# Start-up loads of the gate, up-projection and gain weights placed among the first operand splits, with every load pinned, and the key-row copy moved

A Trainium2 kernel in Tile, reviewed for correctness before it was run.

## The reference

~~~python
import jax, jax.numpy as jnp
from jax import lax
import numpy as np
D_MODEL = 1024
BATCH = 1
SEQ = 512
DEPTH = 1
CHUNK = 64
Q_BLOCK = 128
A_HEADS = 8
A_HEAD_DIM = 64
A_WIDTH = A_HEADS * A_HEAD_DIM
B_HEADS = 8
B_Q_RANK = 256
B_KV_RANK = 128
B_NOPE = 64
B_ROPE = 32
B_V_DIM = 64
B_WIDTH = B_HEADS * B_V_DIM
ROPE_BASE = 10000.0
FFN_HIDDEN = 2816
NORM_EPS = 1e-6
NEG_INF = -1e30
IN_SIZES = (A_WIDTH, A_WIDTH, A_WIDTH, A_HEADS, B_Q_RANK, B_KV_RANK, B_ROPE, D_MODEL, D_MODEL)
IN_WIDTH = 3 * A_WIDTH + A_HEADS + B_Q_RANK + B_KV_RANK + B_ROPE + 2 * D_MODEL
kernel_name = "hybrid_fox_mla_gated_block"
def rms_norm(x, g):
    xf = x.astype(jnp.float32)
    y = xf * lax.rsqrt(jnp.mean(xf * xf, axis=-1, keepdims=True) + NORM_EPS)
    return (y * g.astype(jnp.float32)).astype(x.dtype)
def rope_cos_sin(positions):
    half = B_ROPE // 2
    inv_freq = ROPE_BASE ** (-jnp.arange(half, dtype=jnp.float32) / half)
    ang = positions.astype(jnp.float32)[..., None] * inv_freq
    return jnp.cos(ang), jnp.sin(ang)
def apply_rope(x, cos, sin):
    xf = x.astype(jnp.float32)
    x1, x2 = jnp.split(xf, 2, axis=-1)
    out = jnp.concatenate([x1 * cos - x2 * sin, x2 * cos + x1 * sin], axis=-1)
    return out.astype(x.dtype)
def to_blocks(t):
    b, s = t.shape[0], t.shape[1]
    return t.reshape((b, s // Q_BLOCK, Q_BLOCK) + t.shape[2:]).swapaxes(0, 1)
def from_blocks(t):
    t = t.swapaxes(0, 1)
    return t.reshape((t.shape[0], t.shape[1] * t.shape[2]) + t.shape[3:])
def forgetting_attention(q, k, v, log_f):
    s_len = q.shape[1]
    nb = s_len // Q_BLOCK
    scale = A_HEAD_DIM ** -0.5
    c = jnp.cumsum(log_f, axis=1)
    c_keys = c.transpose(0, 2, 1)
    k_pos = jnp.arange(s_len)
    def one_block(args):
        i, q_i, c_i = args
        q_pos = i * Q_BLOCK + jnp.arange(Q_BLOCK)
        s = jnp.einsum('bqhd,bkhd->bhqk', q_i, k, preferred_element_type=jnp.float32) * scale
        bias = c_i.transpose(0, 2, 1)[..., :, None] - c_keys[..., None, :]
        mask = k_pos[None, :] <= q_pos[:, None]
        s = jnp.where(mask, s + bias, NEG_INF)
        p = jax.nn.softmax(s, axis=-1).astype(v.dtype)
        return jnp.einsum('bhqk,bkhd->bqhd', p, v)
    out = lax.map(one_block, (jnp.arange(nb), to_blocks(q), to_blocks(c)))
    return from_blocks(out)
def latent_attention(q_nope, q_rope, k_nope, k_rope, v):
    s_len = q_nope.shape[1]
    nb = s_len // Q_BLOCK
    scale = (B_NOPE + B_ROPE) ** -0.5
    k_chunk = jnp.arange(s_len) // CHUNK
    def one_block(args):
        i, qn, qr = args
        q_chunk = (i * Q_BLOCK + jnp.arange(Q_BLOCK)) // CHUNK
        s = (jnp.einsum('bqhd,bkhd->bhqk', qn, k_nope, preferred_element_type=jnp.float32)
             + jnp.einsum('bqhr,bkr->bhqk', qr, k_rope, preferred_element_type=jnp.float32))
        s = jnp.where(k_chunk[None, :] <= q_chunk[:, None], s * scale, NEG_INF)
        p = jax.nn.softmax(s, axis=-1).astype(v.dtype)
        return jnp.einsum('bhqk,bkhd->bqhd', p, v)
    out = lax.map(one_block, (jnp.arange(nb), to_blocks(q_nope), to_blocks(q_rope)))
    return from_blocks(out)
def hybrid_mixer(xn, cos, sin, w_in, b_forget, q_a_norm_g, w_q_up, kv_a_norm_g, w_kv_up,
                 w_branch_a, w_branch_b, b_gate, w_out):
    bsz, s_len, _ = xn.shape
    splits = [int(v) for v in np.cumsum(IN_SIZES)[:-1]]
    proj = xn @ w_in
    qa, ka, va, fa, cq, ckv, kr, ga, gb = jnp.split(proj, splits, axis=-1)
    qa = qa.reshape(bsz, s_len, A_HEADS, A_HEAD_DIM)
    ka = ka.reshape(bsz, s_len, A_HEADS, A_HEAD_DIM)
    va = va.reshape(bsz, s_len, A_HEADS, A_HEAD_DIM)
    log_f = jax.nn.log_sigmoid((fa + b_forget).astype(jnp.float32))
    ya = forgetting_attention(qa, ka, va, log_f).reshape(bsz, s_len, A_WIDTH)
    qb = (rms_norm(cq, q_a_norm_g) @ w_q_up).reshape(bsz, s_len, B_HEADS, B_NOPE + B_ROPE)
    q_nope, q_rope = qb[..., :B_NOPE], qb[..., B_NOPE:]
    q_rope = apply_rope(q_rope, cos[:, :, None, :], sin[:, :, None, :])
    kv = (rms_norm(ckv, kv_a_norm_g) @ w_kv_up).reshape(bsz, s_len, B_HEADS, B_NOPE + B_V_DIM)
    k_nope, vb = kv[..., :B_NOPE], kv[..., B_NOPE:]
    k_rope = apply_rope(kr, cos, sin)
    yb = latent_attention(q_nope, q_rope, k_nope, k_rope, vb).reshape(bsz, s_len, B_WIDTH)
    gate_a = jax.nn.sigmoid(ga + b_gate[:D_MODEL])
    gate_b = jax.nn.sigmoid(gb + b_gate[D_MODEL:])
    merged = gate_a * (ya @ w_branch_a) + gate_b * (yb @ w_branch_b)
    return merged @ w_out
def swiglu(xn, w_gate, w_up, w_down):
    return (jax.nn.silu(xn @ w_gate) * (xn @ w_up)) @ w_down
def setup_inputs(seed: int = 0) -> dict:
    key = jax.random.key(seed)
    ks = jax.random.split(key, 20)
    f32 = jnp.float32
    def w(k, shape, fan_in):
        return jax.random.normal(k, shape, f32) * (fan_in ** -0.5)
    def gain(k, shape):
        return 1.0 + 0.05 * jax.random.normal(k, shape, f32)
    x = jax.random.normal(ks[0], (BATCH, SEQ, D_MODEL), f32)
    offsets = jax.random.randint(ks[1], (BATCH, 1), 0, 100000, dtype=jnp.int32)
    positions = offsets + jnp.arange(SEQ, dtype=jnp.int32)[None, :]
    return {
        "x": x,
        "positions": positions,
        "norm_mix_g": gain(ks[2], (DEPTH, D_MODEL)),
        "w_in": w(ks[3], (DEPTH, D_MODEL, IN_WIDTH), D_MODEL),
        "b_forget": jax.random.uniform(ks[4], (DEPTH, A_HEADS), f32, 1.0, 5.0),
        "q_a_norm_g": gain(ks[5], (DEPTH, B_Q_RANK)),
        "w_q_up": w(ks[6], (DEPTH, B_Q_RANK, B_HEADS * (B_NOPE + B_ROPE)), B_Q_RANK),
        "kv_a_norm_g": gain(ks[7], (DEPTH, B_KV_RANK)),
        "w_kv_up": w(ks[8], (DEPTH, B_KV_RANK, B_HEADS * (B_NOPE + B_V_DIM)), B_KV_RANK),
        "w_branch_a": w(ks[9], (DEPTH, A_WIDTH, D_MODEL), A_WIDTH),
        "w_branch_b": w(ks[10], (DEPTH, B_WIDTH, D_MODEL), B_WIDTH),
        "b_gate": 0.02 * jax.random.normal(ks[11], (DEPTH, 2 * D_MODEL), f32),
        "w_out": w(ks[12], (DEPTH, D_MODEL, D_MODEL), D_MODEL),
        "norm_ffn_g": gain(ks[13], (DEPTH, D_MODEL)),
        "w_ffn_gate": w(ks[14], (DEPTH, D_MODEL, FFN_HIDDEN), D_MODEL),
        "w_ffn_up": w(ks[15], (DEPTH, D_MODEL, FFN_HIDDEN), D_MODEL),
        "w_ffn_down": w(ks[16], (DEPTH, FFN_HIDDEN, D_MODEL), FFN_HIDDEN),
        "norm_final_g": gain(ks[17], (D_MODEL,)),
    }
def reference(x, positions, norm_mix_g, w_in, b_forget, q_a_norm_g, w_q_up, kv_a_norm_g,
              w_kv_up, w_branch_a, w_branch_b, b_gate, w_out, norm_ffn_g, w_ffn_gate,
              w_ffn_up, w_ffn_down, norm_final_g):
    cos, sin = rope_cos_sin(positions)
    h = x
    for l in range(DEPTH):
        xn = rms_norm(h, norm_mix_g[l])
        h = h + hybrid_mixer(xn, cos, sin, w_in[l], b_forget[l], q_a_norm_g[l], w_q_up[l],
                             kv_a_norm_g[l], w_kv_up[l], w_branch_a[l], w_branch_b[l],
                             b_gate[l], w_out[l])
        hn = rms_norm(h, norm_ffn_g[l])
        h = h + swiglu(hn, w_ffn_gate[l], w_ffn_up[l], w_ffn_down[l])
    return rms_norm(h, norm_final_g)
_drawn_inputs = setup_inputs
def setup_inputs(seed=0):
    import zlib
    import numpy as np
    out = dict(_drawn_inputs(seed))
    spreads = {}
    factors = {'norm_mix_g': 3.092,
     'q_a_norm_g': 8.0,
     'kv_a_norm_g': 8.0,
     'b_gate': 8.0,
     'norm_ffn_g': 6.667}
    for name, (base, spread) in spreads.items():
        noise = np.random.default_rng([zlib.crc32(name.encode()), seed]).standard_normal(out[name].shape)
        drawn = base * np.exp(spread * noise) if base else spread * noise
        out[name] = __import__('jax').numpy.asarray(drawn.astype(out[name].dtype))
    for name, factor in factors.items():
        out[name] = (out[name] * factor).astype(out[name].dtype)
    return out
~~~

## The kernel before

This version passed the check below.

Parts that the change does not touch are left out, as marked.

~~~python
import math
from contextlib import ExitStack
import concourse.bass as bass
import concourse.tile as tile
from concourse import mybir
from concourse._compat import with_exitstack
F32 = mybir.dt.float32
F32R = mybir.dt.float32r
BF16 = mybir.dt.bfloat16
I32 = mybir.dt.int32
AF = mybir.ActivationFunctionType
ALU = mybir.AluOpType
AX = mybir.AxisListType
P = 128
D = 1024
S = 512
NT = S // P
KC = D // P
NH = 8
CHUNK = 64
HID = 2816
NHC = HID // P
EPS = 1e-6
NEG = -1e30
ROPE = 32
HALF = ROPE // 2
QR = 256
KVR = 128
NFA = 8
MISC0 = 3 * 512
MISCW = NFA + QR + KVR + ROPE
GATE0 = MISC0 + MISCW
SCALE_A = 64 ** -0.5
SCALE_B = 96 ** -0.5
RINT = 12582912.0
PTS = S - P
PTW = 3 * PTS + S
C_ID, C_MASK, C_INVF = 0, 128, 256
# ... lines 39 to 46 left out
def _frac_turn(unit):
    from fractions import Fraction
    pi = Fraction(314159265358979323846264338327950288419716939937510, 10 ** 50)
    t = Fraction(int(unit)) / (2 * pi)
    return float(t - round(t))
@with_exitstack
# ... lines 53 to 58 left out
):
# ... lines 60 to 66 left out
    big = ctx.enter_context(tc.tile_pool(name="big", bufs=1))
    ps = ctx.enter_context(tc.tile_pool(name="ps", bufs=1, space=bass.MemoryType.PSUM))
    def u8(shape, dtype, name):
        return big.tile(shape, dtype, name=name, tag="u8", bufs=17)
    def small(shape, name, dtype=F32, bufs=2):
        return big.tile(shape, dtype, name=name, tag=name, bufs=bufs)
    def tmp(shape, name, dtype=F32):
        return big.tile(shape, dtype, name=name, tag="p", bufs=4)
    def bank(tag, name):
        return ps.tile([P, 512], F32, name=name, tag=tag, bufs=3 if tag == "a" else 5)
    def split(hi, lo, src, scale=None):
        if scale is None:
            one = nc.scalar.copy(out=hi, in_=src)
            two = nc.vector.tensor_tensor(out=lo, in0=src, in1=hi.bitcast(F32), op=ALU.subtract)
        else:
# ... lines 82 to 84 left out
        if pin[1]:
            tc.keep_in_program_order(one)
            tc.keep_in_program_order(two)
    pin = [False, False]
    def matmul(*args, **kw):
        ins = nc.tensor.matmul(*args, **kw)
        if pin[0]:
            tc.keep_in_program_order(ins)
    def transpose128(*args):
        ins = nc.tensor.transpose(*args)
        if pin[0]:
            tc.keep_in_program_order(ins)
    def mm3(o, a, b, start, stop):
        matmul(o, lhsT=a[0], rhs=b[0], start=start, stop=False)
        matmul(o, lhsT=a[0], rhs=b[1], start=False, stop=False)
        matmul(o, lhsT=a[1], rhs=b[0], start=False, stop=stop)
    def weights(src, a, b, spare=False):
        raw = big.tile([P, a, b], F32, name="wraw", tag="wr", bufs=2)
        nc.sync.dma_start(out=raw, in_=src)
        return split_weights(raw, spare)
    def split_weights(raw, spare=False):
        a, b = raw.shape[1:]
        hi = big.tile([P, a, b], F32R, name="whi", tag="pt" if spare else "wh", bufs=4 if spare else 3)
        lo = big.tile([P, a, b], F32R, name="wlo", tag="pt" if spare else "wl", bufs=4 if spare else 3)
        split(hi, lo, raw)
        return hi, lo
    def keep(ins):
        if pin[1]:
            tc.keep_in_program_order(ins)
    def rsqrt(m, n, name, out=None):
        q = small([P, n], name + "_q")
        keep(nc.scalar.activation(out=q, in_=m, func=AF.Ln, scale=-1.0))
        keep(nc.scalar.activation(out=q, in_=q, func=AF.Exp, scale=-0.5))
        t = small([P, n], name + "_t")
        if n == 1:
            keep(nc.vector.scalar_tensor_tensor(out=t, in0=q, scalar=m, in1=q, op0=ALU.mult, op1=ALU.mult))
        else:
            keep(nc.vector.tensor_tensor(out=t, in0=m, in1=q, op=ALU.mult))
            keep(nc.vector.tensor_tensor(out=t, in0=t, in1=q, op=ALU.mult))
        r = small([P, n], name + "_r") if out is None else out
        keep(nc.vector.scalar_tensor_tensor(out=r, in0=t, scalar=3.0, in1=q, op0=ALU.add, op1=ALU.mult))
        return r
    def mean4(out, ss, width):
        keep(nc.vector.tensor_scalar(out=out, in0=ss, scalar1=-4.0 / width, scalar2=-4.0 * EPS, op0=ALU.mult, op1=ALU.add))
    def mean_rsqrt(parts, width, name, out=None):
        m = small([P, 1], name + "_m")
        mean4(m, parts[0], width)
        for p_ in parts[1:]:
            keep(nc.vector.scalar_tensor_tensor(out=m, in0=p_, scalar=-4.0 / width, in1=m, op0=ALU.mult, op1=ALU.add))
        return rsqrt(m, 1, name, out)
    nc.scalar.preload_act_table_set("natural_log_exp_and_others")
    gcol = small([P, KC], "gcol", bufs=1)
    nc.scalar.dma_start(out=gcol, in_=norm_mix_gT)
    mraw = [big.tile([P, 2, MISCW], F32, name="wraw", tag="wr", bufs=2)]
    nc.scalar.dma_start(out=mraw[0][:, 0, :], in_=w_in[0:P, MISC0:GATE0])
    posr = small([P, NT], "posr", I32, bufs=1)
    nc.gpsimd.dma_start(out=posr, in_=positions.rearrange("b (t p) -> p (b t)", p=P))
    rot = big.tile([P, 26, NT * HALF], F32, name="rot", tag="pt", bufs=4)
    def rv(i):
        return rot[:, i, :]
    invf = rv(20)[:, 0:HALF]
    nc.gpsimd.dma_start(out=invf, in_=cst[:, C_INVF:])
    c1 = big.tile([P, C_INVF], F32, name="c1", tag="c1", bufs=1)
    nc.gpsimd.dma_start(out=c1, in_=cst[:, 0:C_INVF])
    stage = big.tile([P, PTW], F32, name="stage", tag="pt", bufs=4)
    tri, krow = stage[:, 0:S], stage[:, S:2 * S]
    bgr = stage[0:16, 1152:1280]
    yfa = u8([P, 4, S], F32, "yfa")
    qrt = yfa[:, 0:2, :].rearrange("p a b -> p (a b)")
    qrow = yfa[96:100, 2, :]
    rbc = [yfa[:, 3, :]]
    krs = big.tile([P, S], F32R, name="krs", tag="krs", bufs=1)
    gm = u8([P, 512], F32, "gm")
    xr = [u8([P, 2, D], F32, f"xr{i}") for i in range(2)]
    sq = xr[1].rearrange("p t (h n) -> p (t h) n", h=2)
    xf = [u8([P, 4, S], F32, f"xf{i}") for i in range(2)]
    pinned = [False]
    def load(out, in_):
        ins = nc.sync.dma_start(out=out, in_=in_)
        if pinned[0]:
            tc.keep_in_program_order(ins)
    def load_xf(k):
        load(out=xf[k // 4][:, k % 4, :], in_=xT[k * P:(k + 1) * P, :])
    def load_rows(t):
        load(out=xr[t // 2][:, t % 2, :], in_=x2[t * P:(t + 1) * P, :])
    nc.gpsimd.dma_start(out=bgr, in_=b_gate.rearrange("o (m p) -> (o m) p", p=P))
    nc.gpsimd.dma_start(out=krow[96:100, :], in_=cst_rows[:, S:])
    nc.gpsimd.dma_start(out=qrow, in_=cst_rows[:, 0:S])
    mh = [u8([P, 4, MISCW], F32R, f"mhi{c}") for c in range(2)]
    ml = [u8([P, 4, MISCW], F32R, f"mlo{c}") for c in range(2)]
    def load_misc(c):
        if c == 0:
            load(out=mraw[0][:, 1, :], in_=w_in[P:2 * P, MISC0:GATE0])
            return
        raw = big.tile([P, 2, MISCW], F32, name="wraw", tag="wr" if c < 2 else "pt", bufs=2 if c < 2 else 4)
        load(out=raw, in_=w_in[c * 256:(c + 1) * 256, MISC0:GATE0].rearrange("(k p) n -> p k n", p=P))
        mraw.append(raw)
    graw = {}
    gw = {}
    early = [8, 9, 10, 11]
    def gate_columns(m):
        return w_in[:, GATE0 + m * P:GATE0 + (m + 1) * P].rearrange("(k p) n -> p k n", p=P)
    def load_gate(n):
        graw[n] = big.tile([P, KC, P], F32, name="wraw", tag="wr" if n < 2 else "pt", bufs=2 if n < 2 else 4)
        load(out=graw[n], in_=gate_columns(early[n]))
    def split_gate(n):
        gw[early[n]] = split_weights(graw[n])
    def split_misc(c):
        k = 2 * (c % 2)
        split(mh[c // 2][:, k:k + 2, :], ml[c // 2][:, k:k + 2, :], mraw[c])
    zb = big.tile([P, 512], BF16, name="zb", tag="p", bufs=4)
    nc.vector.memset(zb, 0.0)
    for _ in range(12):
        matmul(bank("a", "warm"), lhsT=zb[:, 0:P], rhs=zb, start=True, stop=True)
    qraw = u8([P, 2, NH * 96], F32, "qraw")
    qraw = [qraw[:, k, :] for k in range(2)]
    kvraw = []
    def load_up(k):
        if k < 2:
            load(out=qraw[k], in_=w_q_up[k * P:(k + 1) * P, :])
        else:
            kvraw.append(big.tile([P, D], F32, name="wraw", tag="pt", bufs=4))
            load(out=kvraw[0], in_=w_kv_up)
    def load_gains(_):
        load(out=gm[:, 0:QR], in_=q_a_norm_g.broadcast_to([P, QR]))
        load(out=gm[:, QR:QR + KVR], in_=kv_a_norm_g.broadcast_to([P, KVR]))
        load(out=gm[:, 384:384 + NFA], in_=b_forget.broadcast_to([P, NFA]))
    for ld in "f0 m0 f1 f2 m1 f3 f4 m2 f5 f6 m3 f7 r0 r1 r2 r3 u0 u1 w0 g0 w1 w2 u2".split():
        pinned[0] = ld[0] in "fmru"
        {"f": load_xf, "m": load_misc, "w": load_gate, "r": load_rows, "u": load_up, "g": load_gains}[ld[0]](int(ld[1]))
    tc.keep_in_program_order(nc.gpsimd.dma_start(out=tri, in_=cst_tri))
    ident = c1[:, C_ID:C_ID + P]
    zf = rv(16)[:, 0:NT * NFA].rearrange("p (t h) -> p t h", t=NT)
    krr = rot[:, 17:19, :].rearrange("p a b -> p (a b)").rearrange("p (t f) -> p t f", t=NT)
    xTh = [u8([P, 4, S], F32R, f"xTh{i}") for i in range(2)]
    xTl = [u8([P, 4, S], F32R, f"xTl{i}") for i in range(2)]
    def xt(k, cols=slice(None)):
        return xTh[k // 4][:, k % 4, cols], xTl[k // 4][:, k % 4, cols]
    def to_features(rows, hi, lo, t, tag):
        for c in range(2):
            pt = bank(tag, "ptr")
            for j in range(4):
                transpose128(pt[:, j * P:(j + 1) * P], rows[:, (4 * c + j) * P:(4 * c + j + 1) * P], ident)
            cols = slice(t * P, (t + 1) * P)
            split(hi[c][:, :, cols], lo[c][:, :, cols], pt.rearrange("p (j n) -> p j n", j=4))
    sin = rv(19).rearrange("p (t f) -> p t f", t=NT)
    cos = rv(9).rearrange("p (t f) -> p t f", t=NT)
    def rotary_angles():
        post = small([P, NT], "post", bufs=1)
        yield nc.vector.tensor_copy(out=post, in_=posr)
        ang, dig, q0, acc, fr = rv(0), rv(1), rv(2), rv(3), rv(4)
        yield nc.vector.tensor_tensor(
            out=ang.rearrange("p (t f) -> p t f", t=NT),
            in0=post.unsqueeze(2).broadcast_to([P, NT, HALF]),
            in1=invf.unsqueeze(1).broadcast_to([P, NT, HALF]), op=ALU.mult)
        for n, (unit, fa, fb) in enumerate(_turn_constants()):
            yield nc.vector.tensor_scalar(out=dig, in0=ang, scalar1=1.0 / unit, scalar2=RINT, op0=ALU.mult, op1=ALU.add)
            yield nc.vector.tensor_scalar(out=dig, in0=dig, scalar1=-RINT, scalar2=None, op0=ALU.add)
            yield nc.vector.scalar_tensor_tensor(out=ang, in0=dig, scalar=-unit, in1=ang, op0=ALU.mult, op1=ALU.add)
            yield nc.vector.tensor_scalar(out=q0, in0=dig, scalar1=fa, scalar2=RINT, op0=ALU.mult, op1=ALU.add)
            yield nc.vector.tensor_scalar(out=q0, in0=q0, scalar1=-RINT, scalar2=None, op0=ALU.add)
            yield nc.vector.scalar_tensor_tensor(out=fr, in0=dig, scalar=fa, in1=q0, op0=ALU.mult, op1=ALU.subtract)
            yield nc.vector.scalar_tensor_tensor(out=fr, in0=dig, scalar=fb, in1=fr, op0=ALU.mult, op1=ALU.add)
            if n == 0:
                yield nc.vector.tensor_copy(out=acc, in_=fr)
            else:
                yield nc.vector.tensor_tensor(out=acc, in0=acc, in1=fr, op=ALU.add)
        yield nc.vector.scalar_tensor_tensor(out=acc, in0=ang, scalar=1.0 / (2 * math.pi), in1=acc, op0=ALU.mult, op1=ALU.add)
        yield nc.vector.tensor_scalar(out=q0, in0=acc, scalar1=RINT, scalar2=None, op0=ALU.add)
        yield nc.vector.tensor_scalar(out=q0, in0=q0, scalar1=-RINT, scalar2=None, op0=ALU.add)
        yield nc.vector.tensor_tensor(out=acc, in0=acc, in1=q0, op=ALU.subtract)
        t2, sh, ch = rv(5), rv(6), rv(7)
        yield nc.vector.tensor_tensor(out=t2, in0=acc, in1=acc, op=ALU.mult)
        sc = [(-1) ** i * math.pi ** (2 * i + 1) / math.factorial(2 * i + 1) for i in range(7)]
        cc = [(-1) ** i * math.pi ** (2 * i) / math.factorial(2 * i) for i in range(8)]
        for dst, co in ((sh, sc), (ch, cc)):
            yield nc.vector.tensor_scalar(out=dst, in0=t2, scalar1=co[-1], scalar2=None, op0=ALU.mult)
            for a in co[-2:0:-1]:
                yield nc.vector.scalar_tensor_tensor(out=dst, in0=dst, scalar=a, in1=t2, op0=ALU.add, op1=ALU.mult)
            yield nc.vector.tensor_scalar(out=dst, in0=dst, scalar1=co[0], scalar2=None, op0=ALU.add)
        yield nc.vector.tensor_tensor(out=sh, in0=sh, in1=acc, op=ALU.mult)
        flat = "p t f -> p (t f)"
        yield nc.vector.scalar_tensor_tensor(out=sin.rearrange(flat), in0=sh, scalar=2.0, in1=ch, op0=ALU.mult, op1=ALU.mult)
        yield nc.vector.tensor_tensor(out=q0, in0=sh, in1=sh, op=ALU.mult)
        yield nc.vector.tensor_scalar(out=cos.rearrange(flat), in0=q0, scalar1=-2.0, scalar2=1.0, op0=ALU.mult, op1=ALU.add)
    angles = rotary_angles()
    def turn(n):
        for ins in (ins for _, ins in zip(range(n), angles)):
            if pin[1]:
                tc.keep_in_program_order(ins)
    rcol = small([P, NT], "rcol", bufs=1)
    shift = small([P, 112], "shift", bufs=1)
    nc.gpsimd.memset(shift[:, 0:2], 0.0)
    pin[1] = True
    ssx = small([P, NT], "ssx", bufs=1)
    for st in "f0 k0 f1 k1 f2 m1 f3 a1 f4 m2 a1 f5 f6 m3 a1 f7 t0 t1 a8 t2 a8 t3 r0 a9 w0".split():
        n = int(st[1])
        if st[0] == "k":
            split(mh[0][:, n, :], ml[0][:, n, :], mraw[0][:, n, :])
        elif st[0] == "m":
            split_misc(n)
        elif st[0] == "w":
            split_gate(n)
        elif st[0] == "a":
            turn(n)
        elif st[0] == "f":
            split(xTh[n // 4][:, n % 4, :], xTl[n // 4][:, n % 4, :], xf[n // 4][:, n % 4, :], scale=gcol[:, n:n + 1])
        elif st[0] == "r":
            m = small([P, NT], "nx_m", bufs=1)
            mean4(m, ssx, D)
            rsqrt(m, NT, "nx", out=rcol)
        else:
            row = xr[n // 2][:, n % 2, :]
            tc.keep_in_program_order(nc.scalar.activation(out=row, in_=row, func=AF.Square, accum_out=ssx[:, n:n + 1]))
    pin[1] = False
    cq = u8([P, 2, 2, S], F32R, "cq")
    kvs = u8([P, 4, S], F32R, "kvs")
    pms = [bank("b", f"pm{t}") for t in range(NT)]
    def token_rms_rows():
        pr = bank("a", "prb")
        for t in range(NT):
            transpose128(pr[:, t * P:(t + 1) * P], rcol[:, t:t + 1].broadcast_to([P, P]), ident)
        nc.scalar.copy(out=rbc[0], in_=pr)
    jobs = [(t, k, p_) for k in range(6) for t in range(NT) for p_ in range(3)]
    jobs += [(t, k, p_) for t in range(NT) for k in range(6, KC) for p_ in range(3)]
    pin[0] = True
    for n, (t, k, p_) in enumerate(jobs):
        if n == 84:
            token_rms_rows()
        matmul(pms[t][:, :MISCW], lhsT=xt(k, slice(t * P, (t + 1) * P))[p_ == 2],
               rhs=(mh, ml)[p_ == 1][k // 4][:, k % 4, :], start=(k, p_) == (0, 0), stop=(k, p_) == (KC - 1, 2))
    def value_tiles(name):
        vt = [u8([P, 2, NH, P], F32R, f"{name}{i}") for i in range(2)]
        return [vt[t // 2][:, t % 2, :, :] for t in range(NT)]
    def put_values(v, pv, scale=None):
        src = pv.rearrange("p (h d) -> p h d", d=64)
        split(v[:, :, 0:64], v[:, :, 64:128], src, scale)
    va = []
    def project_va(n):
        if n == 0:
            va.extend(value_tiles("va"))
        w = [weights(w_in[c * 512:(c + 1) * 512, 1024 + n * 256:1280 + n * 256].rearrange("(k p) n -> p k n", p=P), 4, 256)
             for c in range(2)]
        for t in range(NT):
            pv = bank("a", "pva")
            for k in range(KC):
# ... lines 331 to 339 left out
    def gates(m):
# ... lines 341 to 352 left out
        nc.scalar.activation(out=g, in_=g, func=AF.Exp, scale=-1.0)
    def narrow(t0, n):
        ss = small([P, 2, n], "mss")
        m = small([P, 2, n], "mm")
        for t in range(t0, t0 + n):
            jk = sq[:, 1 + t % 3, :]
            rt = rcol[:, t:t + 1]
            for j, c0, c1_ in ((0, 8, 264), (1, 264, 392)):
                keep(nc.scalar.activation(out=jk[:, c0 - 8:c1_ - 8], in_=pms[t][:, c0:c1_], func=AF.Square, scale=rt,
                                     accum_out=ss[:, j, t - t0:t - t0 + 1]))
        mean4(m[:, 0, :], ss[:, 0, :], QR)
        mean4(m[:, 1, :], ss[:, 1, :], KVR)
        q = rsqrt(m.rearrange("p j t -> p (j t)"), 2 * n, "mr").rearrange("p (j t) -> p j t", j=2)
        rr = small([P, 2, n], "rr")
        keep(nc.vector.tensor_tensor(out=rr, in0=q, in1=rcol[:, t0:t0 + n].unsqueeze(1).broadcast_to([P, 2, n]), op=ALU.mult))
        for t in range(t0, t0 + n):
            pm = pms[t]
            rt = rcol[:, t:t + 1]
            cn = cns[t] = tmp([P, QR + KVR], "cn")
            keep(nc.vector.scalar_tensor_tensor(out=cn[:, :QR], in0=pm[:, 8:264], scalar=rr[:, 0, t - t0:t - t0 + 1],
                                           in1=gm[:, 0:QR], op0=ALU.mult, op1=ALU.mult))
            keep(nc.vector.scalar_tensor_tensor(out=cn[:, QR:], in0=pm[:, 264:392], scalar=rr[:, 1, t - t0:t - t0 + 1],
                                           in1=gm[:, QR:QR + KVR], op0=ALU.mult, op1=ALU.mult))
            keep(nc.vector.tensor_scalar(out=krr[:, t, :], in0=pm[:, 392:424], scalar1=rt, scalar2=None, op0=ALU.mult))
            keep(nc.vector.scalar_tensor_tensor(out=zf[:, t, :], in0=pm[:, 0:8], scalar=rt, in1=gm[:, 384:384 + NFA],
                                           op0=ALU.mult, op1=ALU.add))
    cns = {}
    def narrow_to_features(t):
        cols = slice(t * P, (t + 1) * P)
        pt = bank("b", "ptc")
        for j in range(3):
            transpose128(pt[:, j * P:(j + 1) * P], cns[t][:, j * P:(j + 1) * P], ident)
        split(cq[:, 0, :, cols], cq[:, 1, :, cols], pt[:, :256].rearrange("p (j n) -> p j n", j=2))
        split(kvs[:, 0, cols], kvs[:, 1, cols], pt[:, 256:384])
    pre = (None for m in early for _ in gates(m))
    stages = iter([11, 0, 4, 0, 3, 0, 1, 1, 2, 0, 0, 1, 4])
    def step():
        for _ in range(next(stages, 0)):
            next(pre, None)
    kr3 = rot[:, 10:16, :].rearrange("p a b -> p (a b)").rearrange("p (t j f) -> p t j f", t=NT, j=3)
    def rotary_key():
        ra, rb = rv(8).rearrange("p (t f) -> p t f", t=NT), rv(5).rearrange("p (t f) -> p t f", t=NT)
        k1, k2 = krr[:, :, 0:HALF], krr[:, :, HALF:ROPE]
        nc.gpsimd.tensor_tensor(out=ra, in0=k1, in1=cos, op=ALU.mult)
        nc.gpsimd.tensor_tensor(out=rb, in0=k2, in1=sin, op=ALU.mult)
        nc.gpsimd.tensor_tensor(out=kr3[:, :, 0, 0:HALF], in0=ra, in1=rb, op=ALU.subtract)
        nc.gpsimd.tensor_tensor(out=ra, in0=k2, in1=cos, op=ALU.mult)
        nc.gpsimd.tensor_tensor(out=rb, in0=k1, in1=sin, op=ALU.mult)
        nc.gpsimd.tensor_tensor(out=kr3[:, :, 0, HALF:ROPE], in0=ra, in1=rb, op=ALU.add)
        for j in (1, 2):
            nc.gpsimd.tensor_copy(out=kr3[:, :, j, :], in_=kr3[:, :, 0, :])
    qn = u8([P, 2, 2, 512], F32R, "qn")
    upw = u8([P, 4, 512], F32R, "upw")
    qrw = [upw[:, c, :].rearrange("p (k n) -> p k n", k=2) for c in range(2)]
    vw = [upw[:, 2, :], upw[:, 3, :]]
    heads8 = "p (h e) -> p h e"
    def split_up():
        for k in range(2):
            src = qraw[k].rearrange(heads8, h=NH)
            split(qn[:, 0, k, :].rearrange(heads8, h=NH), qn[:, 1, k, :].rearrange(heads8, h=NH), src[:, :, 0:64])
            split(qrw[0][:, k, :].rearrange(heads8, h=NH), qrw[1][:, k, :].rearrange(heads8, h=NH), src[:, :, 64:96])
        src = kvraw[0].rearrange(heads8, h=NH)
        split(kvs[:, 2, :].rearrange(heads8, h=NH), kvs[:, 3, :].rearrange(heads8, h=NH), src[:, :, 0:64])
        split(vw[0].rearrange(heads8, h=NH), vw[1].rearrange(heads8, h=NH), src[:, :, 64:128])
    pin[1] = True
    narrow(0, 2)
    turn(6)
    split_gate(1)
    narrow(2, 2)
    turn(100)
    split_up()
    split_gate(2)
    pin[1] = False
    rotary_key()
    nc.scalar.copy(out=krs[96:100, :], in_=krow[96:100, :])
    for t in range(NT):
        step()
        narrow_to_features(t)
    for t in range(NT):
        cols = slice(t * P, (t + 1) * P)
        step()
        pq = bank("b", "pq")
        for k in range(2):
            mm3(pq[:, :256], (cq[:, 0, k, cols], cq[:, 1, k, cols]), (qrw[0][:, k, :], qrw[1][:, k, :]), k == 0, k == 1)
        qs = pq[:, :256].rearrange("p (h e) -> p h e", h=NH)
        cb = cos[:, t, :].unsqueeze(1).broadcast_to([P, NH, HALF])
        sb = sin[:, t, :].unsqueeze(1).broadcast_to([P, NH, HALF])
        q1, q2 = qs[:, :, 0:HALF], qs[:, :, HALF:ROPE]
        dst = qrt[:, t * 256:(t + 1) * 256].rearrange(heads8, h=NH)
        qa = tmp([P, 4, NH, HALF], "qra")
        nc.vector.tensor_tensor(out=qa[:, 0], in0=q1, in1=cb, op=ALU.mult)
        nc.vector.tensor_tensor(out=qa[:, 1], in0=q2, in1=sb, op=ALU.mult)
        nc.vector.tensor_tensor(out=dst[:, :, 0:HALF], in0=qa[:, 0], in1=qa[:, 1], op=ALU.subtract)
        nc.vector.tensor_tensor(out=qa[:, 2], in0=q2, in1=cb, op=ALU.mult)
        nc.vector.tensor_tensor(out=qa[:, 3], in0=q1, in1=sb, op=ALU.mult)
        nc.vector.tensor_tensor(out=dst[:, :, HALF:ROPE], in0=qa[:, 2], in1=qa[:, 3], op=ALU.add)
    step()
    pk = bank("b", "pk")
    for t in range(NT):
        transpose128(pk[0:96, t * P:(t + 1) * P], kr3[:, t, :, :].rearrange("p j f -> p (j f)"), ident)
    nc.scalar.copy(out=krs[0:96, :], in_=pk[0:96, :])
    nc.vector.tensor_tensor(out=krs[64:96, :], in0=pk[64:96, :], in1=krs[64:96, :].bitcast(F32), op=ALU.subtract)
    def rotated_to_features():
        for g in range(2):
            pr = bank("b", "pr")
            for t in range(NT):
                transpose128(pr[:, t * P:(t + 1) * P], qrt[:, t * 256 + g * P:t * 256 + (g + 1) * P], ident)
            prs.append(pr)
        for g in range(2):
            split(qrh[g], qrl[g], prs[g], scale=SCALE_B)
    prs = []
    qr4 = u8([P, 4, S], F32R, "qr4")
    qrh, qrl = [qr4[:, g, :] for g in range(2)], [qr4[:, 2 + g, :] for g in range(2)]
    heads = {}
    step()
    def project_b(j):
# ... lines 469 to 479 left out
        for e in range(2):
            h = 2 * j + e
            hd = two[e]
            own, oth = slice(64 * e, 64 * e + 64), slice(64 - 64 * e, 128 - 64 * e)
            split(hd[own, 0, :], hd[oth, 0, :], pq[own, :], scale=SCALE_B)
            nc.gpsimd.memset(hd[oth, 2, :].bitcast(F32), 0.0)
            split(hd[own, 1, :], hd[own, 2, :], pk_[own, :])
            nc.scalar.copy(out=hd[oth, 1, :], in_=pk_[own, :])
            rows = slice(h % 4 * ROPE, (h % 4 + 1) * ROPE)
            nc.vector.tensor_copy(out=hd[0:32, 3, :], in_=qrh[h // 4][rows, :])
            nc.vector.tensor_copy(out=hd[32:64, 3, :], in_=qrl[h // 4][rows, :])
            nc.scalar.copy(out=hd[64:96, 3, :], in_=qrh[h // 4][rows, :])
            nc.gpsimd.tensor_copy(out=hd[96:100, 3, :], in_=qrow)
            heads["b", h] = hd
            yield
    def project_a(j):
# ... lines 496 to 505 left out
        for e in range(2):
            h = 2 * j + e
            hd = two[e]
            own, oth = slice(64 * e, 64 * e + 64), slice(64 - 64 * e, 128 - 64 * e)
            split(hd[own, 0, :], hd[oth, 0, :], pr[0][own, :], scale=SCALE_A)
            nc.scalar.mul(out=hd[0:64, 2, :], in_=pr[0][own, :], mul=SCALE_A)
            split(hd[own, 1, :], hd[0:64, 3, :], pr[1][own, :])
            nc.scalar.copy(out=hd[oth, 1, :], in_=pr[1][own, :])
            nc.gpsimd.memset(hd[64:70, 2, :].bitcast(F32), -1.0)
            nc.gpsimd.memset(hd[64:70, 3, :].bitcast(F32), 1.0)
            nc.gpsimd.dma_start(out=hd[67:70, 2, :], in_=krs[104 + h:128:8, :])
            nc.gpsimd.dma_start(out=hd[64:67, 3, :], in_=krs[104 + h:128:8, :])
            heads["a", h] = hd
        if j == 3:
            moved = big.tile([P, S], F32, name="rbc", tag="krs", bufs=1)
# ... lines 521 to 532 left out
    def scores(it):
        b, h, W, qc = it.b, it.h, it.W, it.qc
        hd = heads[b, h]
        sp = it.sp = bank("b", "sp")
        matmul(sp[:, :W], lhsT=hd[:, 0, qc], rhs=hd[:, 1, :W], start=True, stop=False)
        if b == "a":
            matmul(sp[:, :W], lhsT=hd[0:70, 2, qc], rhs=hd[0:70, 3, :W], start=False, stop=True)
        else:
            matmul(sp[:, :W], lhsT=hd[:, 0, qc], rhs=hd[:, 2, :W], start=False, stop=False)
            matmul(sp[:, :W], lhsT=hd[0:100, 3, qc], rhs=krs[0:100, :W], start=False, stop=True)
    def softmax_a(it):
        W, sp = it.W, it.sp
# ... lines 545 to 557 left out
    def transpose(it):
        i = it.i
        if i == 0:
            pts[it.b, it.h] = [big.tile([P, PTW], F32R, name=f"pt{c}", tag="pt", bufs=4) for c in "hl"]
        pth, ptl = pts[it.b, it.h]
        pt = bank("b", "pt")
        for kc in range(i + 1):
            transpose128(pt[:, kc * P:(kc + 1) * P], it.pe[:, kc * P:(kc + 1) * P], ident)
        split(block(pth, i), block(ptl, i), pt[:, :it.W].rearrange("p (k n) -> p k n", n=P))
    def values(it):
        b, h = it.b, it.h
# ... lines 569 to 578 left out
        ya = tmp([P, S], "ya")
        nc.scalar.copy(out=ya[0:64, :], in_=py[64:128, :])
        nc.vector.tensor_tensor(out=yf[b][own, h // 2, :], in0=py[0:64, :], in1=ya[0:64, :], op=ALU.add)
    def branch(b, m2, done):
        src = w_branch_a if b == "a" else w_branch_b
        if m2 == 0:
            assert filled[b] == NH
            yT[b] = (u8([P, 4, S], F32R, f"y{b}h"), u8([P, 4, S], F32R, f"y{b}l"))
            for k in range(4):
                split(yT[b][0][:, k, :], yT[b][1][:, k, :], yf[b][:, k, :])
        w = weights(src[:, m2 * 256:(m2 + 1) * 256].rearrange("(k p) n -> p k n", p=P), 4, 256)
        for e in range(2):
            pb = bank("a", "pb")
            for k in range(4):
                c = slice(e * P, (e + 1) * P)
                mm3(pb, (w[0][:, k, c], w[1][:, k, c]), (yT[b][0][:, k, :], yT[b][1][:, k, :]), k == 0, k == 3)
                yield
            done(2 * m2 + e, pb)
    def gate_of(b, m):
        m = m + (8 if b == "b" else 0)
# ... lines 599 to 603 left out
    def done_a(m, pb):
# ... lines 605 to 608 left out
        nc.vector.tensor_tensor(out=g, in0=g, in1=gate_of("b", m), op=ALU.add)
        split(mgd[m // 4][0][:, m % 4, :], mgd[m // 4][1][:, m % 4, :], g)
    for _ in project_b(0):
        step()
# ... lines 613 to 621 left out
    def running_sum():
# ... lines 623 to 636 left out
        nc.vector.scalar_tensor_tensor(out=la.rearrange("p t h -> p (t h)"), in0=zz, scalar=0.0, in1=l[2],
                                       op0=ALU.min, op1=ALU.subtract)
        l2 = small([P, 2, NT, NFA], "l2", F32R, bufs=1)
        split(l2[:, 0], l2[:, 1], la)
        pc = bank("b", "pc")
        order = [(0, 0)] + [(t, part) for t in range(1, NT) for part in range(2)] + [(0, 1)]
        for n, (t, part) in enumerate(order):
            matmul(pc[0:NFA, t * P:S], lhsT=l2[:, part, t, :], rhs=trir[:, 0:S - t * P],
                   start=n == 0, stop=n == 2 * NT - 1)
        c3 = tmp([P, S], "c3", F32R)
        cw = [tmp([NFA, S], f"cw{i}") for i in range(2)]
        nc.scalar.copy(out=c3[0:8, :], in_=pc[0:8, :])
        nc.vector.tensor_tensor(out=cw[0], in0=pc[0:8, :], in1=c3[0:8, :].bitcast(F32), op=ALU.subtract)
        nc.scalar.copy(out=c3[32:40, :], in_=cw[0])
        nc.vector.tensor_copy(out=cw[1], in_=c3[32:40, :].bitcast(F32))
        nc.vector.tensor_tensor(out=c3[64:72, :], in0=cw[0], in1=cw[1], op=ALU.subtract)
        for j in range(3):
            nc.gpsimd.dma_start(out=krs[104 + 8 * j:112 + 8 * j, :], in_=c3[32 * j:32 * j + 8, :])
    class Filler:
        def __init__(self, gens):
# ... lines 657 to 673 left out
    def job_of(job):
        n = int(job[1:])
        if job[0] == "b":
            return ("b", n), project_b(n), 5, 0.6
# ... lines 678 to 686 left out
    fill = Filler(job_of(j) for j in
                  "g12 c0 b1 g13 b2 g14 b3 g15 a0 v0 a1 v1 a2 g0 g1 y0 y3 a3 g3 g4 g5 y1 y2 g2 g7 g6".split())
    items = [Item(b, h, i) for b in "ba" for h in range(NH) for i in range(NT)]
    def start(n):
# ... lines 691 to 726 left out
    while fill.at < len(fill.gens):
        fill.step()
    for m2 in range(4):
        for _ in branch("a", m2, done_a):
            pass
    pin[0] = False
    ha = [u8([P, 2, D], F32, f"ha_{i}") for i in range(2)]
    for t in range(NT):
# ... lines 735 to 746 left out
    for half in range(2):
        nn = slice(half * 512, (half + 1) * 512)
        wo = []
        for c in range(2):
            hi = u8([P, 4, 512], F32R, f"woh{half}{c}")
            lo = u8([P, 4, 512], F32R, f"wol{half}{c}")
            for d in range(2):
                raw = big.tile([P, 2, 512], F32, name="wraw", tag="wr", bufs=2)
                r0 = c * 512 + d * 256
                nc.sync.dma_start(out=raw, in_=w_out[r0:r0 + 256, nn].rearrange("(k p) n -> p k n", p=P))
                split(hi[:, 2 * d:2 * d + 2, :], lo[:, 2 * d:2 * d + 2, :], raw)
            wo.append((hi, lo))
        for t in range(NT):
# ... lines 760 to 766 left out
            if half == 0:
                hn.append(big.tile([P, D], F32, name=f"hn{t}", tag="pt", bufs=4))
# ... lines 769 to 775 left out
    act = [u8([P, 2, 2, S], F32R, f"act{i}") for i in range(NHC // 2)]
    def strip_weights(src, s, spare=False):
        return [weights(src[c * 512:(c + 1) * 512, s * 256:(s + 1) * 256].rearrange("(k p) n -> p k n", p=P), 4, 256,
                        spare and c == 1) for c in range(2)]
# ... lines 780 to 785 left out
    for s in range(NHC // 2):
# ... lines 787 to 796 left out
        for e in range(2):
            sg = tmp([P, S], "sg")
            last = nc.scalar.activation(out=sg, in_=pg[e], func=AF.Silu)
            nc.vector.tensor_tensor(out=sg, in0=pu[e], in1=sg, op=ALU.mult)
            split(act[s][:, e, 0, :], act[s][:, e, 1, :], sg)
    tc.keep_in_program_order(nc.scalar.preload_act_table_set("natural_log_exp_and_others"))
    ssf = small([P, 2 * NT + 1], "ssf", bufs=1)
    for half in range(2):
# ... lines 805 to 818 left out
        NS = NHC // 2
        last = 3
        for s in range(NS - last):
            w = load(s)
            for e in range(2):
                for t in range(NT):
                    step(po[t], s, e, t, w, 0, 512, s == 0 and e == 0, False)
        ws = [(s, load(s)) for s in range(NS - last, NS)]
        for t in range(NT):
            if half == 1 and t == NT - 1:
                for s, w in ws:
                    for e in range(2):
                        step(po[t][:, 0:256], s, e, t, w, 0, 256, False, s == NS - 1 and e == 1)
                late = bank("b", "pd")
                for s, w in ws:
# ... lines 834 to 839 left out
            else:
                for s, w in ws:
                    for e in range(2):
                        step(po[t], s, e, t, w, 0, 512, False, s == NS - 1 and e == 1)
                add(t, po[t], 0, 512, 2 * t + half)
            if half == 1:
# ... lines 846 to 849 left out
                nc.vector.tensor_scalar(out=h1, in0=h1, scalar1=r, scalar2=None, op0=ALU.mult)
                nc.sync.dma_start(out=out2[rows, :], in_=hrow(t))
_INS = ["x", "xT", "positions", "norm_mix_gT", "w_in", "b_forget", "q_a_norm_g", "w_q_up", "kv_a_norm_g", "w_kv_up",
        "w_branch_a", "w_branch_b", "b_gate", "w_out", "norm_ffn_g", "w_ffn_gate", "w_ffn_up", "w_ffn_down",
        "norm_final_g"]
_OUT = ((1, S, D), "float32")
# ... lines 856 to 872 left out
def build(inputs):
# ... lines 874 to 876 left out
    from concourse import mybir as _mybir
    nc = _bacc.Bacc("TRN2", target_bir_lowering=False, num_devices=1)
    inputs = dict(inputs)
    inputs["xT"] = inputs["x"][0].T
    inputs["norm_mix_gT"] = inputs["norm_mix_g"].reshape(KC, P).T
    arrays, args = {}, []
    for name, a in [(n, inputs[n]) for n in _INS] + list(_constants().items()):
        a = _np.ascontiguousarray(a)
        arrays[f"in_{name}_dram"] = a
        args.append(nc.dram_tensor(f"in_{name}_dram", a.shape, _mybir.dt.from_np(a.dtype), kind="ExternalInput").ap())
    args.append(nc.dram_tensor("out_0_dram", _OUT[0], F32, kind="ExternalOutput").ap())
# ... lines 888 to 896 left out
~~~

## The change

The start-up loads on the sync queue are all kept in program order. Those that reuse a staging buffer are issued right after the split that empties it, instead of being listed up front with some left unpinned. The small copy of the constant key rows into `krs` moves into the pinned part of the ScalarE stream, between the two halves of the narrow normalisation. The arithmetic is meant to stay the same; only the issue order changes.

~~~diff
--- before.py
+++ after.py
@@ -157,13 +157,10 @@
     gm = u8([P, 512], F32, "gm")
     xr = [u8([P, 2, D], F32, f"xr{i}") for i in range(2)]
     sq = xr[1].rearrange("p t (h n) -> p (t h) n", h=2)
     xf = [u8([P, 4, S], F32, f"xf{i}") for i in range(2)]
-    pinned = [False]
     def load(out, in_):
-        ins = nc.sync.dma_start(out=out, in_=in_)
-        if pinned[0]:
-            tc.keep_in_program_order(ins)
+        tc.keep_in_program_order(nc.sync.dma_start(out=out, in_=in_))
     def load_xf(k):
         load(out=xf[k // 4][:, k % 4, :], in_=xT[k * P:(k + 1) * P, :])
     def load_rows(t):
         load(out=xr[t // 2][:, t % 2, :], in_=x2[t * P:(t + 1) * P, :])
@@ -208,11 +205,13 @@
     def load_gains(_):
         load(out=gm[:, 0:QR], in_=q_a_norm_g.broadcast_to([P, QR]))
         load(out=gm[:, QR:QR + KVR], in_=kv_a_norm_g.broadcast_to([P, KVR]))
         load(out=gm[:, 384:384 + NFA], in_=b_forget.broadcast_to([P, NFA]))
-    for ld in "f0 m0 f1 f2 m1 f3 f4 m2 f5 f6 m3 f7 r0 r1 r2 r3 u0 u1 w0 g0 w1 w2 u2".split():
-        pinned[0] = ld[0] in "fmru"
-        {"f": load_xf, "m": load_misc, "w": load_gate, "r": load_rows, "u": load_up, "g": load_gains}[ld[0]](int(ld[1]))
+    loads = {"f": load_xf, "m": load_misc, "w": load_gate, "r": load_rows, "u": load_up, "g": load_gains}
+    def start_loads(which):
+        for ld in which.split():
+            loads[ld[0]](int(ld[1]))
+    start_loads("f0 m0 f1 f2 m1 f3 f4 m2 f5 f6 m3 f7 r0 r1 r2 r3")
     tc.keep_in_program_order(nc.gpsimd.dma_start(out=tri, in_=cst_tri))
     ident = c1[:, C_ID:C_ID + P]
     zf = rv(16)[:, 0:NT * NFA].rearrange("p (t h) -> p t h", t=NT)
     krr = rot[:, 17:19, :].rearrange("p a b -> p (a b)").rearrange("p (t f) -> p t f", t=NT)
@@ -276,9 +275,9 @@
     shift = small([P, 112], "shift", bufs=1)
     nc.gpsimd.memset(shift[:, 0:2], 0.0)
     pin[1] = True
     ssx = small([P, NT], "ssx", bufs=1)
-    for st in "f0 k0 f1 k1 f2 m1 f3 a1 f4 m2 a1 f5 f6 m3 a1 f7 t0 t1 a8 t2 a8 t3 r0 a9 w0".split():
+    for st in "f0 k0 f1 k1 l0 f2 m1 l1 f3 a1 f4 m2 l2 a1 f5 f6 m3 l3 a1 f7 t0 t1 a8 t2 a8 t3 r0 a9 w0".split():
         n = int(st[1])
         if st[0] == "k":
             split(mh[0][:, n, :], ml[0][:, n, :], mraw[0][:, n, :])
         elif st[0] == "m":
@@ -286,8 +285,10 @@
         elif st[0] == "w":
             split_gate(n)
         elif st[0] == "a":
             turn(n)
+        elif st[0] == "l":
+            start_loads(("w0", "g0 w1", "u0 u1 w2", "u2")[n])
         elif st[0] == "f":
             split(xTh[n // 4][:, n % 4, :], xTl[n // 4][:, n % 4, :], xf[n // 4][:, n % 4, :], scale=gcol[:, n:n + 1])
         elif st[0] == "r":
             m = small([P, NT], "nx_m", bufs=1)
@@ -417,15 +418,15 @@
     pin[1] = True
     narrow(0, 2)
     turn(6)
     split_gate(1)
+    keep(nc.scalar.copy(out=krs[96:100, :], in_=krow[96:100, :]))
     narrow(2, 2)
     turn(100)
     split_up()
     split_gate(2)
     pin[1] = False
     rotary_key()
-    nc.scalar.copy(out=krs[96:100, :], in_=krow[96:100, :])
     for t in range(NT):
         step()
         narrow_to_features(t)
     for t in range(NT):
~~~

## The check

The check is the build for the chip, then a run in the instruction-level simulator with its race detector on. The run must end, and the outputs must be finite and agree with the reference within bounds. The ways it can end:

A. it passes
B. a data race: two accesses to the same memory (SBUF, PSUM or DRAM) that nothing orders, a PSUM bank conflict among them
C. a semaphore race: a wait that different increments can meet, or an increment or clear that is not ordered with a wait and can change what the wait sees
D. deadlock or hang: instructions wait on each other for ever, whether the build finds the cycle, the simulator stops, or the run times out
E. NaN or inf turns up in an output or on the way
F. wrong values: finite, but they differ from the reference by more than the check allows
G. a read of memory that was never written or still holds another tile's data, or an access out of bounds
H. the build refuses the kernel: no space, an operand or instruction that the hardware rules do not allow, or a check of the builder such as low-precision accumulation
I. the chip stops the program with an error

## The review, before the run

**Staging tag "wr" (2 slots).** The first writes in code order are `mraw[0]`, the raw tile of `m1`, gate 0 and gate 1.
- `l0` issues `w0` after `k0` and `k1`, the only readers of `mraw[0]`.
- `l1` issues `w1` after `split_misc(1)`, the only reader of the other slot.
- Both loads therefore wait on splits that precede them in the code. Those splits need only `f0`–`f2`, `m0` and `m1`, which sit earlier on the sync queue, plus the ScalarE-issued half of `mraw[0]` and `gcol`.
- Later `weights()` tiles of this tag are first written after gate 1 and wait on `split_gate(0)`, as before.

**Staging tag "pt" (4 slots).** `rot`, `stage`, `m2` and `m3` fill it. `w2` (in `l2`, after `m2`) is the fifth tile and `kvraw` (`u2` in `l3`, after `m3`) is the sixth. The order is the same as before, and each reuse follows the split that frees a slot.

**Pinning.** This deserves the least trust, because `w` and `g` loads were unpinned and now can block the queue.
- The sync order becomes `f0 … r3`, `w0`, three gain loads, `w1`, `u0`, `u1`, `w2`, `u2`.
- Each load that waits needs a split whose own inputs are all in the `f0 … r3` part, so no cycle closes through the queue.
- The old list pinned `u2` ahead of the pinned splits that free its slot, and it built. The pin therefore cannot be one chain across engines. Even such a chain would now be satisfiable, since the new program order is itself feasible.

**Tag "u8" (17 slots).** `gm` is now first written at `l1` and `qraw` at `l2`, so the allocation order changes. Up to that point there are `yfa`, `gm`, two `xr`, two `xf`, four `mh`/`ml`, `qraw` and four `xTh`/`xTl`, which makes 15. None of them waits for a slot. `qn` and `upw` are 16 and 17 in `split_up`. `kvs` and `cq` then reuse slots such as those of `xf`, which are read for the last time in the split loop. This is unchanged.

**Reads before loads.**
- `split_gate(0)` is the last stage of the loop, after `l0`.
- `split_gate(1)` and `split_gate(2)` follow the loop.
- `gm` is read in `narrow`.
- `qraw` and `kvraw[0]` are read in `split_up`, after `l2` and `l3`.
- All four `mraw` entries exist after the first `start_loads`.
- Every load string occurs exactly once, 16 in the first call and 7 in the loop, so nothing is lost or loaded twice. `load_gains` covers `gm[:, 0:392]`, which is all that `narrow` reads.

**Dispatch.** `"l"` is tested before the final `else`, so `l0`–`l3` do not fall into the Square branch. The tuple has four entries for indices 0–3. The later function also called `load` is bound long after the last use here.

**Key rows.** `keep(nc.scalar.copy(out=krs[96:100, :], in_=krow[96:100, :]))` depends only on a gpsimd DMA issued near the start. `krs` is the first tile of its one-slot tag; the `rbc` tile of that tag comes much later. The destination rows are disjoint from `krs[0:96]`, and rows 104–127 are filled later. The source is written once, so the earlier copy reads the same data. ScalarE order gains no dependency on later work.

**Races.** All moved accesses are on pool tiles, so read and reuse waits are generated. The Trainium skill's DMA page says that sharing a queue does not order data between DMAs. No moved load depends on that, because each destination is disjoint or guarded by a slot release. DRAM sources are only read.

**PSUM and numerics.** No matmul, start/stop flag, bank or value changes. `split_gate` still fills three `wh`/`wl` slots.

Chances: A 94%, B 1%, C 0.5%, D 2.5%, E 0.3%, F 0.5%, G 0.5%, H 0.5%, I 0.2%.

Forecast: A.

## The result

The version passed the check. It also gave the right result on a Trainium2 chip.

## An earlier try

An earlier version of this change deadlocked:

~~~text
DeadlockException: Deadlock detected!
Tile wraw_133 (needed by I-134, InstDMACopy from kernel.py::163) is waiting for a slot of tag 'wr' of pool 'big' (bufs=2); all of that tag's slots are held by wraw_118, wraw_64.
If the tiles on a line above must be live at the same time, raise bufs= for their tag or give some of them another tag.
  line 893, in kernel: nc, arrays = build(inputs)
  line 888, in build: with _tile.TileContext(nc, schedule_with_timeline_sim=True) as tc:
~~~

From that version to this one:

~~~diff
--- before.py
+++ after.py
@@ -152,23 +152,20 @@
     yfa = u8([P, 4, S], F32, "yfa")
     qrt = yfa[:, 0:2, :].rearrange("p a b -> p (a b)")
     qrow = yfa[96:100, 2, :]
     rbc = [yfa[:, 3, :]]
     krs = big.tile([P, S], F32R, name="krs", tag="krs", bufs=1)
     gm = u8([P, 512], F32, "gm")
     xr = [u8([P, 2, D], F32, f"xr{i}") for i in range(2)]
     sq = xr[1].rearrange("p t (h n) -> p (t h) n", h=2)
     xf = [u8([P, 4, S], F32, f"xf{i}") for i in range(2)]
-    pinned = [False]
     def load(out, in_):
-        ins = nc.sync.dma_start(out=out, in_=in_)
-        if pinned[0]:
-            tc.keep_in_program_order(ins)
+        tc.keep_in_program_order(nc.sync.dma_start(out=out, in_=in_))
     def load_xf(k):
         load(out=xf[k // 4][:, k % 4, :], in_=xT[k * P:(k + 1) * P, :])
     def load_rows(t):
         load(out=xr[t // 2][:, t % 2, :], in_=x2[t * P:(t + 1) * P, :])
     nc.gpsimd.dma_start(out=bgr, in_=b_gate.rearrange("o (m p) -> (o m) p", p=P))
     nc.gpsimd.dma_start(out=krow[96:100, :], in_=cst_rows[:, S:])
     nc.gpsimd.dma_start(out=qrow, in_=cst_rows[:, 0:S])
     mh = [u8([P, 4, MISCW], F32R, f"mhi{c}") for c in range(2)]
     ml = [u8([P, 4, MISCW], F32R, f"mlo{c}") for c in range(2)]
@@ -203,21 +200,23 @@
         if k < 2:
             load(out=qraw[k], in_=w_q_up[k * P:(k + 1) * P, :])
         else:
             kvraw.append(big.tile([P, D], F32, name="wraw", tag="pt", bufs=4))
             load(out=kvraw[0], in_=w_kv_up)
     def load_gains(_):
         load(out=gm[:, 0:QR], in_=q_a_norm_g.broadcast_to([P, QR]))
         load(out=gm[:, QR:QR + KVR], in_=kv_a_norm_g.broadcast_to([P, KVR]))
         load(out=gm[:, 384:384 + NFA], in_=b_forget.broadcast_to([P, NFA]))
-    for ld in "f0 m0 f1 f2 m1 f3 f4 m2 f5 f6 m3 f7 r0 r1 r2 r3 w0 w1 w2 g0 u0 u1 u2".split():
-        pinned[0] = ld[0] in "fmrwgu"
-        {"f": load_xf, "m": load_misc, "w": load_gate, "r": load_rows, "u": load_up, "g": load_gains}[ld[0]](int(ld[1]))
+    loads = {"f": load_xf, "m": load_misc, "w": load_gate, "r": load_rows, "u": load_up, "g": load_gains}
+    def start_loads(which):
+        for ld in which.split():
+            loads[ld[0]](int(ld[1]))
+    start_loads("f0 m0 f1 f2 m1 f3 f4 m2 f5 f6 m3 f7 r0 r1 r2 r3")
     tc.keep_in_program_order(nc.gpsimd.dma_start(out=tri, in_=cst_tri))
     ident = c1[:, C_ID:C_ID + P]
     zf = rv(16)[:, 0:NT * NFA].rearrange("p (t h) -> p t h", t=NT)
     krr = rot[:, 17:19, :].rearrange("p a b -> p (a b)").rearrange("p (t f) -> p t f", t=NT)
     xTh = [u8([P, 4, S], F32R, f"xTh{i}") for i in range(2)]
     xTl = [u8([P, 4, S], F32R, f"xTl{i}") for i in range(2)]
     def xt(k, cols=slice(None)):
         return xTh[k // 4][:, k % 4, cols], xTl[k // 4][:, k % 4, cols]
     def to_features(rows, hi, lo, t, tag):
@@ -271,28 +270,30 @@
     def turn(n):
         for ins in (ins for _, ins in zip(range(n), angles)):
             if pin[1]:
                 tc.keep_in_program_order(ins)
     rcol = small([P, NT], "rcol", bufs=1)
     shift = small([P, 112], "shift", bufs=1)
     nc.gpsimd.memset(shift[:, 0:2], 0.0)
     pin[1] = True
     ssx = small([P, NT], "ssx", bufs=1)
-    for st in "f0 k0 f1 k1 f2 m1 f3 a1 f4 m2 a1 f5 f6 m3 a1 f7 t0 t1 a8 t2 a8 t3 r0 a9 w0".split():
+    for st in "f0 k0 f1 k1 l0 f2 m1 l1 f3 a1 f4 m2 l2 a1 f5 f6 m3 l3 a1 f7 t0 t1 a8 t2 a8 t3 r0 a9 w0".split():
         n = int(st[1])
         if st[0] == "k":
             split(mh[0][:, n, :], ml[0][:, n, :], mraw[0][:, n, :])
         elif st[0] == "m":
             split_misc(n)
         elif st[0] == "w":
             split_gate(n)
         elif st[0] == "a":
             turn(n)
+        elif st[0] == "l":
+            start_loads(("w0", "g0 w1", "u0 u1 w2", "u2")[n])
         elif st[0] == "f":
             split(xTh[n // 4][:, n % 4, :], xTl[n // 4][:, n % 4, :], xf[n // 4][:, n % 4, :], scale=gcol[:, n:n + 1])
         elif st[0] == "r":
             m = small([P, NT], "nx_m", bufs=1)
             mean4(m, ssx, D)
             rsqrt(m, NT, "nx", out=rcol)
         else:
             row = xr[n // 2][:, n % 2, :]
             tc.keep_in_program_order(nc.scalar.activation(out=row, in_=row, func=AF.Square, accum_out=ssx[:, n:n + 1]))
@@ -412,25 +413,25 @@
             split(qn[:, 0, k, :].rearrange(heads8, h=NH), qn[:, 1, k, :].rearrange(heads8, h=NH), src[:, :, 0:64])
             split(qrw[0][:, k, :].rearrange(heads8, h=NH), qrw[1][:, k, :].rearrange(heads8, h=NH), src[:, :, 64:96])
         src = kvraw[0].rearrange(heads8, h=NH)
         split(kvs[:, 2, :].rearrange(heads8, h=NH), kvs[:, 3, :].rearrange(heads8, h=NH), src[:, :, 0:64])
         split(vw[0].rearrange(heads8, h=NH), vw[1].rearrange(heads8, h=NH), src[:, :, 64:128])
     pin[1] = True
     narrow(0, 2)
     turn(6)
     split_gate(1)
+    keep(nc.scalar.copy(out=krs[96:100, :], in_=krow[96:100, :]))
     narrow(2, 2)
     turn(100)
     split_up()
     split_gate(2)
     pin[1] = False
     rotary_key()
-    nc.scalar.copy(out=krs[96:100, :], in_=krow[96:100, :])
     for t in range(NT):
         step()
         narrow_to_features(t)
     for t in range(NT):
         cols = slice(t * P, (t + 1) * P)
         step()
         pq = bank("b", "pq")
         for k in range(2):
             mm3(pq[:, :256], (cq[:, 0, k, cols], cq[:, 1, k, cols]), (qrw[0][:, k, :], qrw[1][:, k, :]), k == 0, k == 1)
~~~

## Which parts matter

Each of these was run through the same check:

- the change without its part at lines 161 to 165 (from `pinned = [False]`) of the kernel before: passed the check

## Why

**The earlier try.** The message names the waiter `wraw_133` ("needed by I-134, InstDMACopy from kernel.py::163") and the holders `wraw_118` and `wraw_64`. Line 163 of that version is the `dma_start` in `load`.

Tile and instruction numbers appear to share one counter. If 118 is the raw tile of `m1`, its load is 119. Then come f3 120, f4 121, m2's tile and load 122 and 123, f5 124, f6 125, m3's 126 and 127, f7 128, and r0 to r3 129 to 132. Gate 0's tile is 133 and its load 134. The count fits, so 64 is `mraw[0]`.

In code order the two holders come first and the load of gate 0 second. The splits `k0`, `k1` and `m1`, which free the holders, come third.

A later releaser alone does not close a cycle. The version before pinned `u2` ahead of the splits that free its "pt" slot, and it built. The missing link is most likely tag "u8", whose tiles are first written in code order.

In the earlier try `gm` (g0) and `qraw` (u0) were written in code before `xTh0` and `mh[0]`, and pinned on the sync queue behind `w0`. On that reading `w0` waited for `k0` and `k1` (or for `m1`). Those waited, through the order of "u8", for `gm` and `qraw`, which waited behind `w0`. In the version before, `u0` and `u1` preceded `w0`, while `w0` and `g0` were unpinned.

**Why this version holds.** The stages run "f0 k0 f1 k1 l0 f2 m1 l1 ... m2 l2 ... m3 l3".
- `f0` and `k0` first-write `xTh0`, `xTl0`, `mh[0]` and `ml[0]` ahead of `gm` and `qraw`. Gate 0 waits only for splits that need nothing behind it on the queue.
- `l1` comes after `split_misc(1)`, so gate 1's slot is freed by earlier code.
- In "pt", `rot`, `stage`, `m2` and `m3` take the four slots. `w2` follows `m2`, and `u2` follows `m3`.
- `f4` and `m2` first-write their "u8" tiles after `gm`. On the sync queue `gm` sits behind `f0` to `r3` and `w0`, which are already satisfiable.

For these loads and splits, code order is therefore a feasible schedule. Pins and tag order only ask for parts of it.

**Data.** All 23 load names occur once, 16 up front and 7 in the loop. `gm` is filled before `narrow`, and `qraw` and `kvraw[0]` before `split_up`. Dropping `g0` would leave `narrow` reading a tile, `gm`, that nothing in the kernel writes.

The test `elif st[0] == "l":` stands before the final `else`. Without it, `l0` would run the Square stage on `xr`. The `krs[96:100, :]` copy reads rows written once by an early gpsimd load and touches no other `krs` rows.

**A small slip.** Placing "w0 g0" before `k0`, with pins kept, would on this account rebuild the cycle: `k0` first-writes `mh[0]` after `gm`, and `gm` sits behind `w0`. This was not run.

**The run with a part left out.** Without the change at `pinned = [False]`, nothing sets the flag any more, so no load through `load` is pinned. That passed, so pinning these loads is not needed to pass the check with the new placement.

**Not settled.** The earlier try and this version differ both in where loads are issued and in the order of `g0`, `u0`, `u1` against the `w` loads. A fully pinned list up front with `g0 u0 u1` ahead of `w0` was not run. The message prints only the "wr" wait, so the "u8" link is an inference.

## On a chip

Little is left open here, since the result shown says this version was also right on a Trainium2 chip. One right result does not show every timing of the loads. The ordering rests on the waits built for each tile, which is what the DMA page of the Trainium skill asks for, because sharing a queue does not order the data. Whether the new issue order is faster is shown by nothing here.

## The review in hindsight

The forecast was right. The deciding step was that each waiting load stands after the split that frees its slot, together with "the new program order is itself feasible". The remark that the pin "cannot be one chain across engines", drawn from the pinned `u2` that built, also stands and helps to read the earlier deadlock.

There is one real gap. The review wrote that "Each load that waits needs a split whose own inputs are all in the `f0 … r3` part, so no cycle closes through the queue". That follows the splits' inputs but not their output tiles, which lie in tag "u8". It noticed that "the allocation order changes" for `gm` and `qraw`, and then checked slot counts and reuse, not the order of first writes.

The order matters even when slots are free. A split that first-writes `mh[0]` must follow whatever the code first-writes earlier in that tag. Listing the first writes of "u8" beside the sync queue would have shown why `w0` may stand before `g0` here, and why `w0` before `g0` in a fully pinned list up front could close a cycle. The feasibility argument covers this case without naming it.

## What to carry to other kernels

When loads become pinned on one queue, check two orders together: which earlier split frees each load's slot, and the order of first writes in every tag that split writes. A tag with free slots can still take part in a cycle, because a tile's first write follows earlier first writes of its tag, and one of those may sit behind the waiting load. Issuing a reusing load after the code that empties its buffer helps to keep program order itself a feasible schedule; here that version built, while one fully pinned list up front did not.
